# A change to a kernel

A Trainium2 kernel in Tile. Each change is traced through the code before it is run; then its result is given, and at the end why.

## The inputs

From the reference program:

~~~python
D_MODEL = 1024
BATCH = 1
SEQ = 2048
DEPTH = 1
D_MIX = D_MODEL
HEAD_DIM = 64
N_Q_HEADS = 8
N_KV_HEADS = 2
Q_PER_KV = N_Q_HEADS // N_KV_HEADS
D_ATTN = N_Q_HEADS * HEAD_DIM
D_CONV = D_MIX - D_ATTN
CONV_WIDTH = 31
WINDOW = 128
BLOCK = 128
N_BUCKETS = 32
MAX_EXACT = N_BUCKETS // 2
MAX_DISTANCE = 128
D_FF = int(math.ceil(8 * D_MODEL / 3 / 256) * 256)
EPS = 1e-6
D_Q = N_Q_HEADS * HEAD_DIM
D_KV = N_KV_HEADS * HEAD_DIM
D_IN = D_Q + 2 * D_KV + 2 * D_CONV
kernel_name = "hymba_conformer_swa_sink_hybrid"
_drawn_inputs = setup_inputs
def setup_inputs(seed: int = 0) -> dict:
    key = jax.random.key(seed)
    ks = jax.random.split(key, 20)
    f = jnp.float32
    nrm = lambda k, shp, sc: jax.random.normal(k, shp, f) * sc
    gain = lambda k, n: 1.0 + 0.05 * jax.random.normal(k, (n,), f)
    return {
        "x": jax.random.normal(ks[0], (BATCH, SEQ, D_MODEL), f),
        "mix_pre_g": gain(ks[1], D_MODEL),
        "mix_post_g": gain(ks[2], D_MODEL),
        "ffn_pre_g": gain(ks[3], D_MODEL),
        "ffn_post_g": gain(ks[4], D_MODEL),
        "w_in": nrm(ks[5], (D_MODEL, D_IN), D_MODEL ** -0.5),
        "conv_dw": nrm(ks[6], (CONV_WIDTH, D_CONV), CONV_WIDTH ** -0.5),
        "conv_dw_b": nrm(ks[7], (D_CONV,), 0.02),
        "conv_ln_g": gain(ks[8], D_CONV),
        "conv_ln_b": nrm(ks[9], (D_CONV,), 0.02),
        "w_conv_pw": nrm(ks[10], (D_CONV, D_CONV), D_CONV ** -0.5),
        "attn_sinks": nrm(ks[11], (N_Q_HEADS,), 0.5),
        "rel_bias": nrm(ks[12], (N_BUCKETS, N_Q_HEADS), 0.5),
        "w_out": nrm(ks[13], (D_MIX, D_MODEL), D_MIX ** -0.5),
        "w_gate": nrm(ks[14], (D_MODEL, D_FF), D_MODEL ** -0.5),
        "w_up": nrm(ks[15], (D_MODEL, D_FF), D_MODEL ** -0.5),
        "w_down": nrm(ks[16], (D_FF, D_MODEL), D_FF ** -0.5),
    }
def setup_inputs(seed=0):
    import zlib
    import numpy as np
    out = dict(_drawn_inputs(seed))
    spreads = {}
    factors = {'conv_ln_b': 3.676, 'attn_sinks': 8.0}
    for name, (base, spread) in spreads.items():
        noise = np.random.default_rng([zlib.crc32(name.encode()), seed]).standard_normal(out[name].shape)
        drawn = base * np.exp(spread * noise) if base else spread * noise
        out[name] = __import__('jax').numpy.asarray(drawn.astype(out[name].dtype))
    for name, factor in factors.items():
        out[name] = (out[name] * factor).astype(out[name].dtype)
    return out
~~~

## The kernel

This version passes the check below. Parts that the changes do not touch are left out, as marked.

~~~python
import math
from contextlib import ExitStack
import numpy as np
import concourse.bacc as bacc
import concourse.bass as bass
import concourse.tile as tile
from concourse import bass_utils, mybir
from concourse._compat import with_exitstack
from concourse.masks import make_identity
F32 = mybir.dt.float32
F32R = mybir.dt.float32r
BF16 = mybir.dt.bfloat16
I8 = mybir.dt.int8
I32 = mybir.dt.int32
AF = mybir.ActivationFunctionType
ALU = mybir.AluOpType
PSUM = bass.MemoryType.PSUM
DRAM = bass.MemoryType.DRAM
S = 2048
D = 1024
DFF = 2816
P = 128
T = 512
NT = S // T
KC = D // P
NF = DFF // P
TAPS = 31
HALO = TAPS - 1
EPS = 1e-6
NEG = -1e30
@with_exitstack
def layer_kernel(ctx, tc, x, xT, cols, rows, sinks, relb, onehot, w_in, w_pw, w_out, w_gate, w_up, w_down, out):
    nc = tc.nc
    ctx.enter_context(nc.allow_non_contiguous_dma(reason="broadcast and skewed constant loads"))
    cst = ctx.enter_context(tc.tile_pool(name="cst", bufs=1))
    sb = ctx.enter_context(tc.tile_pool(name="sb", bufs=1))
    ps = ctx.enter_context(tc.tile_pool(name="ps", bufs=1, space=PSUM))
    dr = ctx.enter_context(tc.tile_pool(name="dr", bufs=1, space=DRAM))
    uid = [0]
    lab = ["X0"]
    def nm(s):
        uid[0] += 1
        return f"{s}@{lab[0]}_{uid[0]}"
    BUFS = dict(x=4, p=4, wx=1, gb=2, hl=8, ql=4, chl=5, mid=6, fa=4, at=2, fc=3, glu=2, yt=1, raw=2, w=6)
    def t_(tag, shape, dt=F32):
        return sb.tile(list(shape), dt, tag=tag, name=nm(tag), bufs=BUFS[tag])
    def f4(tag, shape=(P, D)):
        return t_(tag, shape)
    def f2(tag, shape=(P, T)):
        return t_(tag, shape)
    def hl(tag):
        return t_(tag, (P, 2, T), F32R)
    def sm(n, dt=F32):
        kind = "A" if lab[0][0] == "G" else lab[0][0]
        return sb.tile([P, 8], dt, tag="sm" + kind, name=nm("sm"), bufs=16)[:, 0:n]
    def bank(tag, bufs):
        return ps.tile([P, T], F32, tag=tag, name=nm(tag), bufs=bufs)
    mm = lambda: bank("mm", 4)
    tr = lambda: bank("tr", 3)
    ct = lambda: bank("ct", 1)
# ... lines 61 to 63 left out
    def dve(op):
        def emit(*args, **kw):
# ... lines 66 to 68 left out
            elif pace["main"] is not None and pace["main"] is not pace["tied"]:
                tc.add_manual_dep(
# ... lines 71 to 78 left out
    stt = dve(nc.vector.scalar_tensor_tensor)
    vtt = dve(nc.vector.tensor_tensor)
    vts = dve(nc.vector.tensor_scalar)
    ptt = nc.gpsimd.tensor_tensor
    mat = nc.tensor.matmul
    def split_w(raw, tag):
        w = tag if not isinstance(tag, str) else hl(tag)
        act(w[:, 0], raw, AF.Copy)
        ptt(w[:, 1], raw, w[:, 0].bitcast(F32), ALU.subtract)
        return w
    def weight(src, raw=None, into=("w", "w")):
        if raw is None:
            raw = t_("raw", (P, 2, T))
            nc.sync.dma_start(raw, src)
        return [split_w(raw[:, n], into[n]) for n in range(2)]
    def kweight(src, raw=None):
        hs = weight(src.rearrange("p (a b) -> p a b", a=2), raw)
        return [(hs[k // 4][:, 0, (k % 4) * P : (k % 4 + 1) * P], hs[k // 4][:, 1, (k % 4) * P : (k % 4 + 1) * P]) for k in range(KC)]
    def rsqrt(ssq, n, mean_over):
        v = sm(n)
        y = sm(n)
        t = sm(n)
        vts(v, ssq, 1.0 / mean_over, EPS, ALU.mult, ALU.add)
        vts(y.bitcast(I32), v.bitcast(I32), 1, None, ALU.logical_shift_right)
        vts(y.bitcast(I32), y.bitcast(I32), -1, 0x5F3759DF, ALU.mult, ALU.add)
        for _ in range(3):
            vtt(t, y, y, ALU.mult)
            stt(t, v, -0.5, t, ALU.mult, ALU.mult)
            stt(y, t, 1.5, y, ALU.add, ALU.mult)
        return y
    def rsqrt_one(a, b):
        v, y, w, v64, v16, v4 = (sm(1) for _ in range(6))
        stt(v, a, EPS, b, ALU.add, ALU.add)
        vts(y.bitcast(I32), v.bitcast(I32), 1, None, ALU.logical_shift_right)
        vts(y.bitcast(I32), y.bitcast(I32), -1, 0x5F3759DF - 3 * 2**23 - 2**31, ALU.mult, ALU.add)
        for c, f in ((v64, 64.0), (v16, 16.0), (v4, 4.0)):
            vts(c, v, f, None, ALU.mult)
        for c in (v64, v16, v4):
            stt(w, y, c, y, ALU.mult, ALU.mult)
            stt(y, w, -3.0, y, ALU.add, ALU.mult)
        return y
    def three(o, pairs):
        n = 3 * len(pairs)
        i = 0
        for (sh, sl), (mh, ml) in pairs:
            for a, b in ((sh, mh), (sh, ml), (sl, mh)):
                mat(o, a, b, start=i == 0, stop=i == n - 1)
                i += 1
    ident = cst.tile([P, P], F32, name="ident")
    make_identity(nc, ident)
    NCOL = cols.shape[1]
    colt = cst.tile([P, NCOL], F32, name="colt")
# ... lines 131 to 134 left out
        xt = f4("x", (P, 2, T))
# ... lines 136 to 140 left out
    ones = cst.tile([P, 1], F32, name="ones")
# ... lines 142 to 150 left out
    lnh = cst.tile([P, 8], F32, name="lnh")
    vts(lnh, colt[:, 20:28], 0.5, None, ALU.mult)
    snk = cst.tile([P, 8], F32, name="snk")
    nc.sync.dma_start(snk, sinks.partition_broadcast(P))
    nsnk = cst.tile([P, 8], F32, name="nsnk")
    vts(nsnk, snk, -1.0, None, ALU.mult)
    mixT = dr.tile([KC, P, S], F32, name="mixT")
    h_scr = dr.tile([S, D], F32, name="h_scr")
    neg = cst.tile([P, 1], F32, name="neg")
    nc.vector.memset(neg, NEG)
    upper = cst.tile([P, P], I8, name="upper")
# ... lines 162 to 165 left out
    kz = cst.tile([P, 2, P + T], F32R, name="kz")
    nc.gpsimd.memset(kz[:, :, 0:P].bitcast(F32), 0.0)
    junk = cst.tile([P, D], BF16, name="junk")
    vtok = cst.tile([P, 5, P], F32, name="vtok")
    glu_scr = dr.tile([4, P, S], F32, name="glu_scr")
    hn_scr = dr.tile([S, D], F32, name="hn_scr")
    y_scr = dr.tile([4, P, S], F32, name="y_scr")
    qs = {}
    started = set()
    def load_x(t):
        lab[0] = f"A{t}"
        xs = []
        for i in range(4):
            xt = f4("x", (P, 2, T))
            nc.sync.dma_start(xt, xT[2 * i : 2 * i + 2, :, t * T : (t + 1) * T].rearrange("c p t -> p c t"))
            xs.append(xt)
        return [xs, sum_squares(t, xs)]
    def sum_squares(t, xs):
        lab[0] = f"A{t}"
        acc = f2("gb")
        for i in range(4):
            sq = f4("wx", (P, 2, T))
            act(sq, xs[i], AF.Square)
            for j in range(2):
                if i == 0 and j == 0:
                    continue
                (ptt if t else vtt)(acc, sq[:, 0] if i == 0 else acc, sq[:, j], ALU.add)
        return acc
    def norm_x(t, xs, acc):
        lab[0] = f"A{t}"
# ... lines 196 to 204 left out
        lab[0] = f"A{t}"
# ... lines 206 to 208 left out
        rb = f2("gb")
        act(rb, o, AF.Copy)
        yield rb
    def split_x(t, xs, rb, ks):
        lab[0] = f"A{t}"
        hn = []
# ... lines 215 to 226 left out
    def stage_a(t, hn, before_kv, hooks, post=None):
        L = f"A{t}"
        lab[0] = L
        raw0 = [w0 if t == 0 else None]
        rb = None
        def proj(u):
            w = kweight(w_in[u], raw0.pop() if raw0 else None)
            o = mm()
            three(o, [(w[k], (hn[k][:, 0], hn[k][:, 1])) for k in range(KC)])
            return o
        def step(u):
            if u in hooks:
                hooks[u]()
            lab[0] = L
# ... lines 241 to 268 left out
        lab[0] = L
# ... lines 270 to 311 left out
    def stage_b(t):
        L = f"B{t}"
# ... lines 314 to 398 left out
        live = {}
# ... lines 400 to 406 left out
    def conv_in(t, c):
        g = t_("glu", (P, 576))[:, 0 : HALO + T]
        if t == 0:
            nc.vector.memset(g[:, 0:HALO], 0.0)
            nc.sync.dma_start(g[:, HALO:], glu_scr[c, :, 0:T])
        else:
            nc.sync.dma_start(g, glu_scr[c, :, t * T - HALO : (t + 1) * T])
        y = f2("fc")
        vts(y, g[:, 0:T], dwh[:, c, 0:1], dwb[:, c : c + 1], ALU.mult, ALU.add)
        return g, y
    def turner(yt, ycs):
        def turn(c):
            b = ct()
            for s in range(4):
                nc.tensor.transpose(b[:, s * P : (s + 1) * P], ycs[c][:, s * P : (s + 1) * P], ident)
            act(yt[:, :, c * P : (c + 1) * P], b.rearrange("p (s c) -> p s c", c=P), AF.Copy)
        return turn
    def stage_taps(t):
        L = f"C{t}"
# ... lines 426 to 436 left out
    def stage_tail(t):
        L = f"C{t}"
        lab[0] = L
        yt = t_("yt", (P, 4, 4 * P))
        ycs = []
        turn = turner(yt, ycs)
        for c in range(4):
            lab[0] = L
            y = f2("fc")
            nc.sync.dma_start(y, y_scr[c, :, t * T : (t + 1) * T])
            ycs.append(y)
            turn(c)
            yield 0.5
        yield from conv_tail(t, yt)
    def stage_c(t):
        L = f"C{t}"
        lab[0] = L
        yt = t_("yt", (P, 4, 4 * P))
# ... lines 455 to 473 left out
        lab[0] = L
# ... lines 475 to 477 left out
    def conv_tail(t, yt):
        L = f"C{t}"
        lab[0] = L
# ... lines 481 to 489 left out
        lab[0] = L
# ... lines 491 to 520 left out
    def stage_x():
        lab[0] = "X0"
        rel = cst.tile([32, 8], F32, name="rel")
# ... lines 524 to 530 left out
        b_scr = dr.tile([8, P, 2 * P], F32, name="b_scr")
# ... lines 532 to 538 left out
        yield 0.1
    def ss(s):
        return slice((s % 4) * P, (s % 4 + 1) * P)
    def block_half(acc, units, n, first, L, bank_of, s0=0):
        cs = slice(n * T, (n + 1) * T)
        for i in range(len(acc)):
            s = i + s0
            lab[0] = L
            o = bank_of()
            three(o, [((a[s // 4][:, 0, ss(s)], a[s // 4][:, 1, ss(s)]), (w[:, 0], w[:, 1])) for a, w in units])
            if first:
                nc.vector.tensor_copy(acc[i][:, cs], o)
            else:
                vtt(acc[i][:, cs], acc[i][:, cs], o, ALU.add)
            yield 0.65 * len(units)
    def load_gb(row):
        gb = []
        for n in range(2):
            t = f2("gb")
            nc.sync.dma_start(t, rows[row, n * T : (n + 1) * T].partition_broadcast(P))
            gb.append(t)
        return gb
    def post_scale(acc, gb, r):
        for n in range(2):
            cs = slice(n * T, (n + 1) * T)
            stt(acc[:, cs], acc[:, cs], r, gb[n], ALU.mult, ALU.mult)
    def stage_w(w, spill, G, atag, htag, mtag, bank_of, norm=None, ready=None):
        L = f"W{w}"
        lab[0] = L
        acc = [f4(atag) for _ in range(4)]
        def acts(gi):
            aa = []
            if ready and G * gi >= 4:
                ready()
                lab[0] = L
            for c in range(G * gi, G * gi + G):
                m = f2(mtag)
                nc.sync.dma_start(m, mixT[c, :, w * T : (w + 1) * T])
                a = hl(htag)
                act(a[:, 0], m, AF.Copy)
                vtt(a[:, 1], m, a[:, 0].bitcast(F32), ALU.subtract)
                aa.append([a])
            return aa
        nxt = acts(0)
        for gi in range(KC // G):
            aa = nxt
            for n in range(2):
                lab[0] = L
                if n == 1 and gi + 1 < KC // G:
                    nxt = acts(gi + 1)
                ws = weight(w_out[2 * gi : 2 * gi + 2, :, n * T : (n + 1) * T].rearrange("c p t -> p c t"))
                yield from block_half(acc, list(zip(aa, ws)), n, gi == 0, L, bank_of)
        tail = norm_w(w, spill, acc, mtag)
        if norm:
            norm(tail)
        else:
            yield from tail
    def norm_w(w, spill, acc, mtag):
        L = f"W{w}"
        lab[0] = L
        gb = load_gb(0)
        ssq = sm(4)
# ... lines 601 to 604 left out
        for s in range(4):
            lab[0] = L
            post_scale(acc[s], gb, r[:, s : s + 1])
            r0 = w * T + s * P
            if s == (2 if mtag == "fa" else 0):
                xt = f4("wx")
                nc.sync.dma_start(xt, x[r0 : r0 + P])
                (vtt if w in WV else ptt)(acc[s], xt, acc[s], ALU.add)
            else:
                for n in range(2):
                    cs = slice(n * T, (n + 1) * T)
                    xt = f2(mtag if s == 1 else "fa")
                    nc.sync.dma_start(xt, x[r0 : r0 + P, cs])
                    (vtt if w in WV or w == 0 and s % 2 else ptt)(acc[s][:, cs], xt, acc[s][:, cs], ALU.add)
            nc.sync.dma_start(h_scr[r0 : r0 + P], acc[s])
            act(junk, acc[s], AF.Square, accum_out=ssq2[:, s : s + 1])
            yield 1.5
        lab[0] = L
        r2 = rsqrt(ssq2, 4, D)
        for s in range(4):
            act(acc[s], acc[s], AF.Copy, scale=r2[:, s : s + 1])
            if spill:
                r0 = w * T + s * P
                nc.sync.dma_start(hn_scr[r0 : r0 + P], acc[s])
        yield 0.1
        hns[w] = acc
    hns = {}
    def load_cols(w, k, tag):
        t = f2(tag, (P, 4, P))
        nc.sync.dma_start(t, hn_scr[w * T : (w + 1) * T, k * P : (k + 1) * P].rearrange("(s p) c -> p s c", p=P))
        return t
    def split_f(x, w):
        act(w[:, 0], x, AF.Copy)
        return w
    def lo(x, w, on_pool):
        (ptt if on_pool else vtt)(w[:, 1], x, w[:, 0].bitcast(F32), ALU.subtract)
    OPTAG = {
        0: dict(B11=["x"] * 4, B21=["hl"] * 4, T1=["hl"] * 4, T2=["ql"] * 4, T3=["p"] * 4,
                T4=["yt", "yt", "mid", "mid"], B22=["mid"] * 4),
        2: dict(B11=["ql"] * 4, B21=["mid"] * 4, T1=["hl"] * 4, T2=["hl"] * 4, T3=["p"] * 4,
                T4=["yt", "yt", "mid", "mid"], B22=["x"] * 4),
    }
    COLTAG = {0: ["fa"] * 4, 2: ["fc", "at", "fc", "at"]}
    def turned(w, k, bank_of, tag):
        c = load_cols(w, k, tag)
        b = bank_of()
        for s in range(4):
            nc.tensor.transpose(b[:, s * P : (s + 1) * P], c[:, s], ident)
        return b
    def op_tile(ws, ops, n, k, spare):
        tag = OPTAG[ws[0]][n][k]
        if tag == "yt":
            if "yt" not in spare:
                spare["yt"] = t_("yt", (P, 2, 2, T), F32R)
            w = spare["yt"][:, k]
        else:
            w = hl(tag)
        ops.setdefault(n, []).append(w)
        return w
    def stage_h_plain(ws, ops, n, w, off):
        L = f"H{ws[0]}"
        for k in range(4):
            lab[0] = L
            b = turned(w, k + off, tr, COLTAG[ws[0]][k])
            g = g_ffn[:, k + off : k + off + 1]
            o = op_tile(ws, ops, n, k, {})
            act(o[:, 0], b, AF.Copy, scale=g)
            stt(o[:, 1], b, g, o[:, 0].bitcast(F32), ALU.mult, ALU.subtract)
            yield 2.0
    def stage_h_sums(ws, ops):
        L = f"H{ws[0]}"
        spare = {}
        for k in range(4):
            lab[0] = L
            ct_ = COLTAG[ws[0]]
            g1, g2 = g_ffn[:, k : k + 1], g_ffn[:, k + 4 : k + 5]
            b11 = turned(ws[0], k, ct, ct_[0])
            b12 = turned(ws[1], k, tr, ct_[1])
            b22 = turned(ws[1], k + 4, tr, ct_[2])
            b21 = turned(ws[0], k + 4, tr, ct_[3])
            r = t_("chl", (P, 2, T))
            t = t_("chl", (P, 2, T))
            act(r[:, 0], b11, AF.Copy, scale=g1)
            act(r[:, 1], b12, AF.Copy, scale=g1)
            yield 1.5
            lab[0] = L
            stt(r[:, 0], b12, g1, r[:, 0], ALU.mult, ALU.subtract)
            stt(t[:, 0], b22, g2, r[:, 0], ALU.mult, ALU.subtract)
            stt(r[:, 1], b22, g2, r[:, 1], ALU.mult, ALU.subtract)
            stt(t[:, 1], b21, g2, t[:, 0], ALU.mult, ALU.subtract)
            yield 2.5
            for n, x in (("T1", r[:, 0]), ("T2", t[:, 0]), ("T3", r[:, 1]), ("T4", t[:, 1])):
                lab[0] = L
                o = op_tile(ws, ops, n, k, spare)
                act(o[:, 0], x, AF.Copy)
                lo(x, o, n != "T2")
                yield 0.8
    STEPS = [("A", "A11", "B11"), ("C", "S1", "T1"), ("B", "S2", "T2"), ("A", "A12", "B21"),
             ("B", "S3", "T3"), ("C", "S4", "B22"), ("B", "A22", "T4")]
    MATS = [(src, pr) for pr in range(NF // 2) for src in (w_gate, w_up)]
    def product(o, w, op, first):
        n = 0
        for k in range(4):
            ks = slice(k * P, (k + 1) * P)
            for a, b in ((0, 0), (0, 1), (1, 0)):
                mat(o, w[:, a, ks], op[k][:, b], start=first and n == 0, stop=n == 11, skip_group_check=not first)
                n += 1
    def stage_pre(ws, ops, mid, keep):
        L = f"F{ws[0]}"
        raws = {}
        wops = {}
        def loads(m):
            if m < PRE:
                lab[0] = L
                src, pr = MATS[m]
                raws[m] = t_("raw", (P, 2, T))
                nc.sync.dma_start(raws[m], src[2 * pr].rearrange("p (a b) -> p a b", a=2))
        def split(q):
            m, i = divmod(q, 2)
            if m < PRE:
                lab[0] = L
                wops[q] = split_f(raws[m][:, i], hl("w"))
                lo(raws[m][:, i], wops[q], i == 1)
                if i == 1:
                    loads(m + 2)
        loads(0)
        loads(1)
        for q in range(2):
            split(q)
        sg = None
        for m in range(PRE):
            started.add(f"P{ws[0]}.{m}")
            gate = MATS[m][0] is w_gate
            lab[0] = L
            split(2 * m + 2)
            u = t_("chl", (P, 2, T))
            o = mm()
            product(o, wops.pop(2 * m), ops["B11"], True)
            act(u[:, 0], o, AF.Copy)
            nc.sync.dma_start(keep[m], u[:, 0])
            yield 2.76
            split(2 * m + 3)
            lab[0] = L
            o = mm()
            product(o, wops.pop(2 * m + 1), ops["B21"], True)
            v = u[:, 1]
            vtt(v, u[:, 0], o, ALU.add)
            if gate:
                act(v, v, AF.Silu)
                sg = v
            else:
                vtt(v, v, sg, ALU.mult)
                nc.sync.dma_start(mid[0, MATS[m][1]], v)
            yield 2.76
    def stage_p1(ws, ops, mid, keep):
        L = f"F{ws[0]}"
        raws = {}
# ... lines 762 to 765 left out
        def loads(m):
            if m < len(MATS):
                lab[0] = L
                src, pr = MATS[m]
                r0 = t_("raw", (P, 2, T))
                nc.sync.dma_start(r0, src[2 * pr].rearrange("p (a b) -> p a b", a=2))
                r1 = t_("chl", (P, 2, T))
                nc.sync.dma_start(r1, src[2 * pr + 1].rearrange("p (a b) -> p a b", a=2))
                raws[m] = dict(A11=r0[:, 0], A12=r0[:, 1], A21=r1[:, 0], A22=r1[:, 1])
        def sums(m):
            if m < len(MATS):
                lab[0] = L
                r = raws[m]
                s12 = t_("chl", (P, 2, T))
                r["S1"], r["S2"] = s12[:, 0], s12[:, 1]
                vtt(r["S1"], r["A21"], r["A22"], ALU.add)
                vtt(r["S2"], r["S1"], r["A11"], ALU.subtract)
                s34 = t_("chl", (P, 2, T))
                r["S3"], r["S4"] = s34[:, 0], s34[:, 1]
                vtt(r["S3"], r["A11"], r["A21"], ALU.subtract)
                vtt(r["S4"], r["A12"], r["S2"], ALU.subtract)
        wops = {}
        kept = {}
        def split(q):
            if q < len(todo):
                m, j, i, n = todo[q]
                lab[0] = L
                wops[q] = split_f(raws[m][STEPS[i][1]], hl("w"))
                lo(raws[m][STEPS[i][1]], wops[q], i in POOL_LO)
        def fetch(m):
            if m < PRE:
                lab[0] = L
                kept[m] = f2("gb")
                nc.sync.dma_start(kept[m], keep[m])
        loads(0)
        sums(0)
# ... lines 802 to 806 left out
        for q, (m, j, i, nst) in enumerate(todo):
# ... lines 808 to 840 left out
            else:
# ... lines 842 to 848 left out
                else:
                    s = sg.pop(i)
                    vtt(s, s, v, ALU.mult)
                    blocks[i] = s
                    if i in (3, 4, 6):
                        nc.sync.dma_start(mid[{3: 0, 4: 4, 6: 1}[i], pr], s)
                    if i == 5:
                        a11, a22, a21 = blocks[3], blocks[4], s
                        for to, o_, p_, op, q_ in ((5, a22, a21, ALU.add, a22), (3, a21, a11, ALU.subtract, a21),
                                                   (2, a11, a22, ALU.subtract, a11)):
                            ptt(o_, p_, q_, op)
                            nc.sync.dma_start(mid[to, pr], o_)
                    if i == 6:
                        ptt(s, s, blocks[3], ALU.subtract)
                        nc.sync.dma_start(mid[6, pr], s)
            if j == nst - 4:
                sums(m + 1)
# ... lines 866 to 870 left out
    def stage_tsums(td):
        L = "G0"
        for pr in range(NF // 2):
            lab[0] = L
            b = [f2("fc"), f2("fc"), f2("fc"), t_("glu", (P, 576))[:, 0:T]]
            for i, (f, n) in enumerate(((0, 0), (0, 1), (1, 0), (1, 1))):
                nc.sync.dma_start(b[i], w_down[2 * pr + f, :, n * T : (n + 1) * T])
            yield 8
            b11, b12, b21, b22 = b
            for to, o, p_, q_ in ((0, b11, b12, b11), (2, b12, b22, b12), (1, b22, b22, b11), (3, b21, b21, b22)):
                lab[0] = L
                vtt(o, p_, q_, ALU.subtract)
                nc.sync.dma_start(td[to, pr], o)
                yield 6
    def stage_down(ams, td):
        L = "G0"
        lab[0] = L
        npr = NF // 2
        banks = [tr(), tr(), tr(), ct(), mm(), mm(), mm(), mm()]
        steps = [(ty, pr) for ty in range(7) for pr in range(npr)]
        raws, opsd = {}, {}
        def source(ty, pr):
            if ty in (0, 1, 6):
                n = ty == 6
                return w_down[2 * pr + (ty > 0), :, n * T : (n + 1) * T]
            return td[{2: 1, 3: 2, 4: 3, 5: 0}[ty], pr]
        def load(i):
            if i < len(steps):
                lab[0] = L
                ty, pr = steps[i]
                ra = t_("chl", (P, 2, T))
                for g in range(2):
                    nc.sync.dma_start(ra[:, g], ams[g][ty, pr])
                rb = f2("fa")
                nc.sync.dma_start(rb, source(ty, pr))
                raws[i] = ra, rb
        def split(i):
            if i < len(steps):
                lab[0] = L
                ra, rb = raws.pop(i)
                b = split_f(rb, hl("w"))
                lo(rb, b, False)
                a = []
                for g in range(2):
                    w = split_f(ra[:, g], hl("hl"))
                    lo(ra[:, g], w, g == 1)
                    a.append(w)
                opsd[i] = a, b
        def chain(i, b, start, stop):
            a, w = opsd[i]
            ah, al = a[b // 4][:, 0, ss(b)], a[b // 4][:, 1, ss(b)]
            for z, (p_, q_) in enumerate(((ah, w[:, 0]), (ah, w[:, 1]), (al, w[:, 0]))):
                mat(banks[b], p_, q_, start=start and z == 0, stop=stop and z == 2, skip_group_check=True)
        kept = {}
        def home(name, tag, b):
            if (name, b // 2) not in kept:
                kept[name, b // 2] = f4(tag, (P, 2, T))
            return kept[name, b // 2][:, b % 2]
        def copy(b, out, src):
            if b % 2:
                act(out, src, AF.Copy)
            else:
                nc.vector.tensor_copy(out, src)
        ssq_e = sb.tile([P, 8], F32, tag="sse", name=nm("sse"), bufs=1)
        def after(ty, b):
            lab[0] = L
            o = banks[b]
            if ty == 0:
                copy(b, home("u1", "ql", b), o)
            elif ty == 1:
                nc.vector.tensor_copy(home("c11", "x", b), o)
                act(o, home("u1", "ql", b), AF.Copy)
                if b % 2:
                    del kept["u1", b // 2]
                    lf.add(f"Y{b}", scale_even(b // 2))
            elif ty == 2:
                copy(b, home("x2", "ql", b), o)
            elif ty == 3:
                vtt(home("p7", "mid", b), o, home("x2", "ql", b), ALU.subtract)
            elif ty == 4:
                nc.vector.tensor_copy(home("c21", "p", b), o)
                act(o, home("x2", "ql", b), AF.Copy)
            elif ty == 5:
                c22 = home("p7", "mid", b)
                vtt(c22, c22, o, ALU.add)
                if b % 2:
                    lf.add(f"O{b}", finish_odd(b // 2))
        gbs = []
        def scale_even(h):
            lab[0] = L
            if not gbs:
                gbs.extend(load_gb(1))
            for b in (2 * h, 2 * h + 1):
                c = home("c11", "x", b)
                act(junk[:, 0:T], c, AF.Square, scale=D**-0.5, accum_out=ssq_e[:, b : b + 1])
                ptt(c, c, gbs[0], ALU.mult)
                yield 4.0
                lab[0] = L
        def rows_of(b, odd):
            r0 = (2 * (b // 4) + odd) * T + (b % 4) * P
            return slice(r0, r0 + P)
        def finish_odd(h):
            lab[0] = L
            ssq = sm(4)
            for j in range(2):
                b = 2 * h + j
                for n, c in enumerate((home("c21", "p", b), home("p7", "mid", b))):
                    act(junk[:, 0:T], c, AF.Square, scale=D**-0.5, accum_out=ssq[:, 2 * n + j : 2 * n + j + 1])
                    ptt(c, c, gbs[n], ALU.mult)
                yield 2.0
                lab[0] = L
            vtt(ssq[:, 0:2], ssq[:, 0:2], ssq[:, 2:4], ALU.add)
            r = rsqrt(ssq[:, 0:2], 2, 1)
            for j in range(2):
                b = 2 * h + j
                ht = f4("wx")
                nc.sync.dma_start(ht, h_scr[rows_of(b, 1)])
                for n, c in enumerate((home("c21", "p", b), home("p7", "mid", b))):
                    cs = slice(n * T, (n + 1) * T)
                    stt(c, c, r[:, j : j + 1], ht[:, cs], ALU.mult, ALU.add)
                    nc.sync.dma_start(out[rows_of(b, 1), cs], c)
                yield 2.0
                lab[0] = L
        LAST = 4
        nn = len(steps) - LAST
        for i in range(3):
            load(i)
        split(0)
        for i in range(nn):
            ty, pr = steps[i]
            load(i + 3)
            split(i + 1)
            for b in range(8):
                lab[0] = L
                chain(i, b, ty == 0 and pr == 0, pr == npr - 1)
                if pr == npr - 1:
                    after(ty, b)
                yield 0.69
            del opsd[i]
        load(len(steps) - 1)
        for i in range(nn + 1, len(steps)):
            split(i)
        hts = {}
        def load_h(b):
            if b < 8:
                hts[b] = f4("chl")
                nc.sync.dma_start(hts[b], h_scr[rows_of(b, 0)])
        load_h(0)
        load_h(1)
        for grp in ([0, 1], [2, 3], [4, 5], [6], [7]):
            ng = len(grp)
            lab[0] = L
            ssq = sm(4)
            for j, b in enumerate(grp):
                lab[0] = L
                for i in range(nn, len(steps)):
                    chain(i, b, False, i == len(steps) - 1)
                act(junk[:, 0:T], banks[b], AF.Square, scale=D**-0.5, accum_out=ssq[:, j : j + 1])
                yield 2.76
            lab[0] = L
            es = ssq_e[:, grp[0] : grp[0] + ng]
            if ng == 1:
                r = rsqrt_one(ssq[:, 0:1], es)
            else:
                vtt(ssq[:, 0:ng], ssq[:, 0:ng], es, ALU.add)
                r = rsqrt(ssq[:, 0:ng], ng, 1)
            for j, b in enumerate(grp):
                g = f2("fa")
                stt(g, banks[b], r[:, j : j + 1], gbs[1], ALU.mult, ALU.mult)
                (vtt if b == 7 else ptt)(g, g, hts[b][:, T:], ALU.add)
                nc.sync.dma_start(out[rows_of(b, 0), T:], g)
                c = home("c11", "x", b)
                stt(c, c, r[:, j : j + 1], hts[b][:, 0:T], ALU.mult, ALU.add)
                nc.sync.dma_start(out[rows_of(b, 0), 0:T], c)
                load_h(b + 2)
    class Lane:
        def __init__(self, rate, lag):
            self.lag = lag
            self.rate = rate
            self.rates = {}
            self.items = []
            self.credit = 0.0
            self.done = set()
            self.hold = lambda: False
        def add(self, name, gen, needs=None):
            self.items.append((name, gen, needs))
        def pump(self, dt):
# ... lines 1058 to 1060 left out
            while self.items and self.credit > 0:
# ... lines 1062 to 1075 left out
                tc.cur_priority = p0
                paced[0] = False
        def until(self, name):
            while name not in self.done:
                assert self.items, name
                n, gen, needs = self.items[0]
                assert not needs or needs(), n
                for c in gen:
                    assert c is not None
                self.done.add(n)
                self.items.pop(0)
    RC0, RC1, RC2, RC3, RW0, RW, RB, LC = 0.8, 0.8, 0.33, 0.6, 1.7, 0.9, 0.8, 100
    NWARM = 18
    CJ = 22
    YT = 5
    HZ = 6
    HY = 10
    YC = 3
    YP = 0.5
    YL = 12
    AHEAD = 3
    PRE = 14
    POOL_LO = (3, 6)
    WV = [1, 2, 3]
    PRE_S0, PRE_S2 = 6, 6
    H1, H2, H3, H4 = 0, 4, 7, 11
    lb = Lane(RB, 0)
    lc = Lane(RC0, LC)
    lw = Lane(RW0, 0)
    lf = Lane(1.2, 0)
    lh = Lane(1.2, 0)
    lanes = [lb, lc, lw, lf, lh]
    lc.rates = {"C0": RC0, "C1": RC1, "T2": RC2, "T3": RC2}
    lw.rates = {"W0": RW0, "C2": 1.2, "C3": RW, "TS": 1.0}
    def run(gen):
        for c in gen:
            for lane in lanes:
                lane.pump(c)
    def mark(gen, name):
        for c in gen:
            yield c
            started.add(name)
    lb.add("X", stage_x(), lambda: 1 in xa)
    lw.add("W0", stage_w(0, True, 2, "x", "hl", "fa", mm), lambda: "A3" in started and "C0" in lc.done)
    TGA = [["hl"] * 8, ["mid"] * 4 + ["hl"] * 4] * 2
    xa = {}
    warm = mm()
    for _ in range(NWARM):
# ... lines 1124 to 1132 left out
            def h1(t=t + 1):
                xa[t] = load_x(t)
            def h2(t=t + 1):
                xa[t].append(norm_x(t, *xa[t]))
                next(xa[t][2])
            def h3(t=t + 1):
                xa[t][2] = next(xa[t][2])
            def h4(t=t + 1):
                hn_a[t] = split_x(t, xa[t][0], xa[t][2], range(4))
# ... lines 1142 to 1149 left out
    mids = [dr.tile([7, NF // 2, P, T], F32, name=f"mids{i}") for i in range(2)]
    td = dr.tile([4, NF // 2, P, T], F32, name="td")
    keeps = [dr.tile([PRE, P, T], F32, name=f"keeps{i}") for i in range(2)]
    ws, ops = (0, 1), {}
    for n, off in (("B11", 0), ("B21", 4)):
        lh.add(n, stage_h_plain(ws, ops, n, 0, off))
    run(stage_w(1, True, 2, "mid", "hl", "at", mm, norm=lambda g: lh.add("N1", g)))
    lc.hold = lambda: "N1" not in lh.done
    lb.until("B3")
    lh.until("B21")
    lh.add("S0", stage_h_sums(ws, ops), lambda: f"P0.{PRE_S0}" in started)
    lh.add("H0", stage_h_plain(ws, ops, "B22", 1, 4))
    run(stage_pre(ws, ops, mids[0], keeps[0]))
    run(stage_p1(ws, ops, mids[0], keeps[0]))
    lc.until("T2")
    lc.rates["T3"] = RC3
    for t in (2, 3):
        lw.add(f"C{t}", stage_tail(t), lambda t=t: f"T{t}" in lc.done)
    ws, ops = (2, 3), {}
    run(stage_w(2, True, 2, "mid", "hl", "at", mm, norm=lambda g: lh.add("N2", g), ready=lambda: lw.until("C2")))
    for n, off in (("B11", 0), ("B21", 4)):
        lh.add("2" + n, stage_h_plain(ws, ops, n, 2, off))
    def c3():
        lc.until("T3")
        lw.until("C3")
    run(stage_w(3, True, 2, "x", "hl", "at", mm, norm=lambda g: lh.add("N3", g), ready=c3))
    lh.until("2B21")
    lh.add("S2", stage_h_sums(ws, ops), lambda: f"P2.{PRE_S2}" in started)
    lh.add("H2", stage_h_plain(ws, ops, "B22", 3, 4))
    lw.add("TS", stage_tsums(td))
    run(stage_pre(ws, ops, mids[1], keeps[1]))
    run(stage_p1(ws, ops, mids[1], keeps[1]))
    lw.until("TS")
    run(stage_down(mids, td))
def _bucket_onehot():
    d = np.arange(P)
    df = np.maximum(d, 1).astype(np.float32)
    large = 16 + (np.log(df / np.float32(16)) / np.float32(math.log(8)) * np.float32(16)).astype(np.int32)
    bucket = np.where(d < 16, d, np.minimum(large, 31))
    oh = np.zeros((32, 2 * P), np.float32)
    i = np.arange(2 * P - 1)
    oh[bucket[(P - 1 - i) % P], i] = 1.0
    return oh
def kernel(x, mix_pre_g, mix_post_g, ffn_pre_g, ffn_post_g, w_in, conv_dw, conv_dw_b,
# ... lines 1194 to 1201 left out
    rows = cc(np.stack([f(mix_post_g), f(ffn_post_g)]))
# ... lines 1203 to 1210 left out
    def kblocks(w):
        n = w.shape[1] // P
        return cc(w.reshape(-1, P, n, P).transpose(2, 1, 0, 3).reshape(n, P, -1))
# ... lines 1214 to 1231 left out
    aps = [nc.dram_tensor(n, a.shape, F32, kind="ExternalInput").ap() for n, a in args]
    out = nc.dram_tensor("out", (S, D), F32, kind="ExternalOutput").ap()
# ... lines 1234 to 1239 left out
~~~

## The check

Each version is built for the chip and then run in the instruction-level simulator with its race detector on. The run must end, and the outputs must be finite and agree with the reference within bounds. A version can fail by a data race, a semaphore race, a deadlock, NaN or inf, wrong values, a read of memory that it has not written, or a refusal by the build. The simulator fills memory that was never written with NaN and refuses most reads of bytes that still belong to an earlier tile. Tile gives a tile its slot at its first write; tiles of one tag take their slots in the order in which the code first writes them, while other ready work may be reordered; a deadlock over slots is found when the kernel is built.

## Change 1, to the kernel above

~~~diff
--- before.py
+++ after.py
@@ -613,7 +613,7 @@
             else:
                 for n in range(2):
                     cs = slice(n * T, (n + 1) * T)
-                    xt = f2(mtag if s == 1 else "fa")
+                    xt = f2(mtag if s == 1 or w > 1 else "fa")
                     nc.sync.dma_start(xt, x[r0 : r0 + P, cs])
                     (vtt if w in WV or w == 0 and s % 2 else ptt)(acc[s][:, cs], xt, acc[s][:, cs], ALU.add)
             nc.sync.dma_start(h_scr[r0 : r0 + P], acc[s])
@@ -641,8 +641,8 @@
     OPTAG = {
         0: dict(B11=["x"] * 4, B21=["hl"] * 4, T1=["hl"] * 4, T2=["ql"] * 4, T3=["p"] * 4,
                 T4=["yt", "yt", "mid", "mid"], B22=["mid"] * 4),
-        2: dict(B11=["ql"] * 4, B21=["mid"] * 4, T1=["hl"] * 4, T2=["hl"] * 4, T3=["p"] * 4,
-                T4=["yt", "yt", "mid", "mid"], B22=["x"] * 4),
+        2: dict(B11=["ql"] * 4, B21=["mid"] * 4, T1=["hl"] * 4, T2=["hl"] * 4, T3=["x"] * 4,
+                T4=["yt", "yt", "mid", "mid"], B22=["p"] * 4),
     }
     COLTAG = {0: ["fa"] * 4, 2: ["fc", "at", "fc", "at"]}
     def turned(w, k, bank_of, tag):
@@ -791,7 +791,7 @@
                 m, j, i, n = todo[q]
                 lab[0] = L
                 wops[q] = split_f(raws[m][STEPS[i][1]], hl("w"))
-                lo(raws[m][STEPS[i][1]], wops[q], i in POOL_LO)
+                lo(raws[m][STEPS[i][1]], wops[q], ws[0] and i in POOL_LO)
         def fetch(m):
             if m < PRE:
                 lab[0] = L
@@ -856,10 +856,10 @@
                         a11, a22, a21 = blocks[3], blocks[4], s
                         for to, o_, p_, op, q_ in ((5, a22, a21, ALU.add, a22), (3, a21, a11, ALU.subtract, a21),
                                                    (2, a11, a22, ALU.subtract, a11)):
-                            ptt(o_, p_, q_, op)
+                            (ptt if ws[0] else vtt)(o_, p_, q_, op)
                             nc.sync.dma_start(mid[to, pr], o_)
                     if i == 6:
-                        ptt(s, s, blocks[3], ALU.subtract)
+                        (ptt if ws[0] else vtt)(s, s, blocks[3], ALU.subtract)
                         nc.sync.dma_start(mid[6, pr], s)
             if j == nst - 4:
                 sums(m + 1)
@@ -872,23 +872,45 @@
         L = "G0"
         for pr in range(NF // 2):
             lab[0] = L
-            b = [f2("fc"), f2("fc"), f2("fc"), t_("glu", (P, 576))[:, 0:T]]
+            wx = f4("wx", (P, 2, T))
+            b = [wx[:, 0], wx[:, 1], f2("gb"), f2("gb")]
             for i, (f, n) in enumerate(((0, 0), (0, 1), (1, 0), (1, 1))):
                 nc.sync.dma_start(b[i], w_down[2 * pr + f, :, n * T : (n + 1) * T])
-            yield 8
+            yield 3
             b11, b12, b21, b22 = b
             for to, o, p_, q_ in ((0, b11, b12, b11), (2, b12, b22, b12), (1, b22, b22, b11), (3, b21, b21, b22)):
                 lab[0] = L
                 vtt(o, p_, q_, ALU.subtract)
                 nc.sync.dma_start(td[to, pr], o)
-                yield 6
-    def stage_down(ams, td):
-        L = "G0"
+                yield 1
+    def finish(L, gb, jobs):
+        lab[0] = L
+        n_ = len(jobs)
+        ssq = sm(4)
+        for j, (rows_, halves) in enumerate(jobs):
+            for n in range(2):
+                act(junk[:, 0:T], halves[n], AF.Square, scale=D**-0.5, accum_out=ssq[:, 2 * n + j : 2 * n + j + 1])
+                ptt(halves[n], halves[n], gb[n], ALU.mult)
+            yield 2.0
+            lab[0] = L
+        vtt(ssq[:, 0:n_], ssq[:, 0:n_], ssq[:, 2 : 2 + n_], ALU.add)
+        r = rsqrt(ssq[:, 0:n_], n_, 1)
+        for j, (rows_, halves) in enumerate(jobs):
+            ht = f4("wx")
+            nc.sync.dma_start(ht, h_scr[rows_])
+            for n in range(2):
+                cs = slice(n * T, (n + 1) * T)
+                stt(halves[n], halves[n], r[:, j : j + 1], ht[:, cs], ALU.mult, ALU.add)
+                nc.sync.dma_start(out[rows_, cs], halves[n])
+            yield 2.0
+            lab[0] = L
+    def stage_p2(ws, am, td, last=False):
+        L = f"G{ws[0]}"
         lab[0] = L
         npr = NF // 2
-        banks = [tr(), tr(), tr(), ct(), mm(), mm(), mm(), mm()]
+        banks = [mm() for _ in range(4)]
         steps = [(ty, pr) for ty in range(7) for pr in range(npr)]
-        raws, opsd = {}, {}
+        rawa, rawb, opsd = {}, {}, {}
         def source(ty, pr):
             if ty in (0, 1, 6):
                 n = ty == 6
@@ -898,27 +920,24 @@
             if i < len(steps):
                 lab[0] = L
                 ty, pr = steps[i]
-                ra = t_("chl", (P, 2, T))
-                for g in range(2):
-                    nc.sync.dma_start(ra[:, g], ams[g][ty, pr])
-                rb = f2("fa")
-                nc.sync.dma_start(rb, source(ty, pr))
-                raws[i] = ra, rb
+                rawa[i] = f2("fa")
+                nc.sync.dma_start(rawa[i], am[ty, pr])
+                if pr % 2 == 0:
+                    rb = t_("mid", (P, 2, T))
+                    for j in range(min(2, npr - pr)):
+                        nc.sync.dma_start(rb[:, j], source(ty, pr + j))
+                        rawb[i + j] = rb[:, j]
         def split(i):
             if i < len(steps):
                 lab[0] = L
-                ra, rb = raws.pop(i)
-                b = split_f(rb, hl("w"))
-                lo(rb, b, False)
-                a = []
-                for g in range(2):
-                    w = split_f(ra[:, g], hl("hl"))
-                    lo(ra[:, g], w, g == 1)
-                    a.append(w)
+                b = split_f(rawb[i], hl("w" if last else "hl"))
+                lo(rawb.pop(i), b, False)
+                a = split_f(rawa[i], hl("hl"))
+                lo(rawa.pop(i), a, False)
                 opsd[i] = a, b
         def chain(i, b, start, stop):
             a, w = opsd[i]
-            ah, al = a[b // 4][:, 0, ss(b)], a[b // 4][:, 1, ss(b)]
+            ah, al = a[:, 0, ss(b)], a[:, 1, ss(b)]
             for z, (p_, q_) in enumerate(((ah, w[:, 0]), (ah, w[:, 1]), (al, w[:, 0]))):
                 mat(banks[b], p_, q_, start=start and z == 0, stop=stop and z == 2, skip_group_check=True)
         kept = {}
@@ -926,72 +945,59 @@
             if (name, b // 2) not in kept:
                 kept[name, b // 2] = f4(tag, (P, 2, T))
             return kept[name, b // 2][:, b % 2]
-        def copy(b, out, src):
+        def copy(b, o, src):
             if b % 2:
-                act(out, src, AF.Copy)
+                act(o, src, AF.Copy)
             else:
-                nc.vector.tensor_copy(out, src)
-        ssq_e = sb.tile([P, 8], F32, tag="sse", name=nm("sse"), bufs=1)
+                nc.vector.tensor_copy(o, src)
+        sse = sm(4) if last else None
+        gbs = []
+        def rows_of(b, odd):
+            r0 = ws[odd] * T + b * P
+            return slice(r0, r0 + P)
+        def scale_even(h):
+            for b in (2 * h, 2 * h + 1):
+                lab[0] = L
+                c = home("c11", "x", b)
+                act(junk[:, 0:T], c, AF.Square, scale=D**-0.5, accum_out=sse[:, b : b + 1])
+                ptt(c, c, gbs[0], ALU.mult)
+                yield 4.0
         def after(ty, b):
             lab[0] = L
             o = banks[b]
             if ty == 0:
-                copy(b, home("u1", "ql", b), o)
+                copy(b, home("u1", "p", b), o)
             elif ty == 1:
                 nc.vector.tensor_copy(home("c11", "x", b), o)
-                act(o, home("u1", "ql", b), AF.Copy)
+                act(o, home("u1", "p", b), AF.Copy)
                 if b % 2:
                     del kept["u1", b // 2]
-                    lf.add(f"Y{b}", scale_even(b // 2))
             elif ty == 2:
-                copy(b, home("x2", "ql", b), o)
+                copy(b, home("x2", "p", b), o)
             elif ty == 3:
-                vtt(home("p7", "mid", b), o, home("x2", "ql", b), ALU.subtract)
+                vtt(home("p7", "x", b), o, home("x2", "p", b), ALU.subtract)
+                if b == 3:
+                    gbs.extend(load_gb(1))
+                if b == 3 and last:
+                    for h in range(2):
+                        lf.add(f"Y{h}", scale_even(h))
             elif ty == 4:
                 nc.vector.tensor_copy(home("c21", "p", b), o)
-                act(o, home("x2", "ql", b), AF.Copy)
+                act(o, home("x2", "p", b), AF.Copy)
+                if b % 2:
+                    del kept["x2", b // 2]
             elif ty == 5:
-                c22 = home("p7", "mid", b)
+                c22 = home("p7", "x", b)
                 vtt(c22, c22, o, ALU.add)
                 if b % 2:
-                    lf.add(f"O{b}", finish_odd(b // 2))
-        gbs = []
-        def scale_even(h):
-            lab[0] = L
-            if not gbs:
-                gbs.extend(load_gb(1))
-            for b in (2 * h, 2 * h + 1):
-                c = home("c11", "x", b)
-                act(junk[:, 0:T], c, AF.Square, scale=D**-0.5, accum_out=ssq_e[:, b : b + 1])
-                ptt(c, c, gbs[0], ALU.mult)
-                yield 4.0
-                lab[0] = L
-        def rows_of(b, odd):
-            r0 = (2 * (b // 4) + odd) * T + (b % 4) * P
-            return slice(r0, r0 + P)
-        def finish_odd(h):
-            lab[0] = L
-            ssq = sm(4)
-            for j in range(2):
-                b = 2 * h + j
-                for n, c in enumerate((home("c21", "p", b), home("p7", "mid", b))):
-                    act(junk[:, 0:T], c, AF.Square, scale=D**-0.5, accum_out=ssq[:, 2 * n + j : 2 * n + j + 1])
-                    ptt(c, c, gbs[n], ALU.mult)
-                yield 2.0
-                lab[0] = L
-            vtt(ssq[:, 0:2], ssq[:, 0:2], ssq[:, 2:4], ALU.add)
-            r = rsqrt(ssq[:, 0:2], 2, 1)
-            for j in range(2):
-                b = 2 * h + j
-                ht = f4("wx")
-                nc.sync.dma_start(ht, h_scr[rows_of(b, 1)])
-                for n, c in enumerate((home("c21", "p", b), home("p7", "mid", b))):
-                    cs = slice(n * T, (n + 1) * T)
-                    stt(c, c, r[:, j : j + 1], ht[:, cs], ALU.mult, ALU.add)
-                    nc.sync.dma_start(out[rows_of(b, 1), cs], c)
-                yield 2.0
-                lab[0] = L
-        LAST = 4
+                    lf.add(f"O{ws[0]}.{b}", finish(L, gbs, [
+                        (rows_of(j, 1), (home("c21", "p", j), home("p7", "x", j))) for j in (b - 1, b)]))
+            elif not last:
+                copy(b, home("c12", "p", b), o)
+                if b % 2:
+                    lf.add(f"E{ws[0]}.{b}", finish(L, gbs, [
+                        (rows_of(j, 0), (home("c11", "x", j), home("c12", "p", j))) for j in (b - 1, b)]))
+        LAST = 4 if last else 0
         nn = len(steps) - LAST
         for i in range(3):
             load(i)
@@ -1000,24 +1006,26 @@
             ty, pr = steps[i]
             load(i + 3)
             split(i + 1)
-            for b in range(8):
+            for b in range(4):
                 lab[0] = L
                 chain(i, b, ty == 0 and pr == 0, pr == npr - 1)
                 if pr == npr - 1:
                     after(ty, b)
                 yield 0.69
             del opsd[i]
+        if not last:
+            return
         load(len(steps) - 1)
         for i in range(nn + 1, len(steps)):
             split(i)
         hts = {}
         def load_h(b):
-            if b < 8:
+            if b < 4:
                 hts[b] = f4("chl")
                 nc.sync.dma_start(hts[b], h_scr[rows_of(b, 0)])
         load_h(0)
         load_h(1)
-        for grp in ([0, 1], [2, 3], [4, 5], [6], [7]):
+        for grp in ([0, 1], [2], [3]):
             ng = len(grp)
             lab[0] = L
             ssq = sm(4)
@@ -1028,7 +1036,7 @@
                 act(junk[:, 0:T], banks[b], AF.Square, scale=D**-0.5, accum_out=ssq[:, j : j + 1])
                 yield 2.76
             lab[0] = L
-            es = ssq_e[:, grp[0] : grp[0] + ng]
+            es = sse[:, grp[0] : grp[0] + ng]
             if ng == 1:
                 r = rsqrt_one(ssq[:, 0:1], es)
             else:
@@ -1037,7 +1045,7 @@
             for j, b in enumerate(grp):
                 g = f2("fa")
                 stt(g, banks[b], r[:, j : j + 1], gbs[1], ALU.mult, ALU.mult)
-                (vtt if b == 7 else ptt)(g, g, hts[b][:, T:], ALU.add)
+                (vtt if b == 3 else ptt)(g, g, hts[b][:, T:], ALU.add)
                 nc.sync.dma_start(out[rows_of(b, 0), T:], g)
                 c = home("c11", "x", b)
                 stt(c, c, r[:, j : j + 1], hts[b][:, 0:T], ALU.mult, ALU.add)
@@ -1084,7 +1092,7 @@
                     assert c is not None
                 self.done.add(n)
                 self.items.pop(0)
-    RC0, RC1, RC2, RC3, RW0, RW, RB, LC = 0.8, 0.8, 0.33, 0.6, 1.7, 0.9, 0.8, 100
+    RC0, RC1, RC2, RC3, RW0, RW, RB, LC = 0.8, 0.8, 0.3, 0.6, 1.7, 0.9, 0.8, 100
     NWARM = 18
     CJ = 22
     YT = 5
@@ -1097,16 +1105,17 @@
     PRE = 14
     POOL_LO = (3, 6)
     WV = [1, 2, 3]
-    PRE_S0, PRE_S2 = 6, 6
+    PRE_S0, PRE_S2 = 6, 2
     H1, H2, H3, H4 = 0, 4, 7, 11
     lb = Lane(RB, 0)
     lc = Lane(RC0, LC)
     lw = Lane(RW0, 0)
     lf = Lane(1.2, 0)
     lh = Lane(1.2, 0)
-    lanes = [lb, lc, lw, lf, lh]
+    lt = Lane(1.2, 0)
+    lanes = [lb, lc, lw, lf, lh, lt]
     lc.rates = {"C0": RC0, "C1": RC1, "T2": RC2, "T3": RC2}
-    lw.rates = {"W0": RW0, "C2": 1.2, "C3": RW, "TS": 1.0}
+    lw.rates = {"W0": RW0, "C2": RW, "W2": RW, "C3": RW, "W3": RW}
     def run(gen):
         for c in gen:
             for lane in lanes:
@@ -1165,22 +1174,19 @@
     lc.rates["T3"] = RC3
     for t in (2, 3):
         lw.add(f"C{t}", stage_tail(t), lambda t=t: f"T{t}" in lc.done)
+        lw.add(f"W{t}", stage_w(t, True, 2, "mid", "ql", "at", tr))
     ws, ops = (2, 3), {}
-    run(stage_w(2, True, 2, "mid", "hl", "at", mm, norm=lambda g: lh.add("N2", g), ready=lambda: lw.until("C2")))
     for n, off in (("B11", 0), ("B21", 4)):
-        lh.add("2" + n, stage_h_plain(ws, ops, n, 2, off))
-    def c3():
-        lc.until("T3")
-        lw.until("C3")
-    run(stage_w(3, True, 2, "x", "hl", "at", mm, norm=lambda g: lh.add("N3", g), ready=c3))
-    lh.until("2B21")
+        lw.add(n, stage_h_plain(ws, ops, n, 2, off))
+    lt.add("TS", stage_tsums(td))
+    run(stage_p2((0, 1), mids[0], td))
+    lw.until("B21")
     lh.add("S2", stage_h_sums(ws, ops), lambda: f"P2.{PRE_S2}" in started)
     lh.add("H2", stage_h_plain(ws, ops, "B22", 3, 4))
-    lw.add("TS", stage_tsums(td))
     run(stage_pre(ws, ops, mids[1], keeps[1]))
+    lf.until("E0.3")
     run(stage_p1(ws, ops, mids[1], keeps[1]))
-    lw.until("TS")
-    run(stage_down(mids, td))
+    run(stage_p2(ws, mids[1], td, True))
 def _bucket_onehot():
     d = np.arange(P)
     df = np.maximum(d, 1).astype(np.float32)
~~~

### Trace

1. Hunks in order.
 - `norm_w`: for w > 1 the residual pieces use tag "at" (2 slots) instead of "fa".
 - `OPTAG[2]`: T3 moves to "x" and B22 to "p".
 - `stage_p1`: some Pool subtracts move to Vector when `ws[0]` is 0.
 - `stage_tsums`: tiles become one "wx" and two "gb"; yields are 3 and 1.
 - `finish` is new; `stage_down` becomes `stage_p2`, with four mm banks, operands in "fa", "mid" and "hl" (one of them in "w" when `last`), and homes in "p" and "x".
 - Rates change: RC2, PRE_S2, `lw.rates`, new lane `lt`.
 - Schedule: C2, W2, C3, W3, B11, B21 go on `lw`, TS on `lt`, all beside `run(stage_p2((0, 1), mids[0], td))`; the last p2 follows the second `stage_p1`.

2. Operand legality. The moved Vector ops read and write SBUF tiles. `ptt` in `finish` and `scale_even` touches homes and gb, all SBUF. PSUM banks are read by Scalar and Vector only, one PSUM tensor input each: `vtt(home("p7"...), o, home("x2"...))`. The Trainium skill's PSUM page bars GpSimd from PSUM, and no `ptt` names a bank. Legal.

3. Is `td` written before p2 reads it? TS costs 3 + 4 = 7 per pr, at rate 1.2. Main yields 4 × 0.69 = 2.76 a step, hence about 3.3 credit a step. ty 2 starts at step 22, loaded at i = 19 with about 63 credit; pr 0 and 1 need 14. The last, pr 10, is loaded at i = 29, about 96 credit against 77. Writes come first in code, so the DRAM dependency orders them.

4. Does `rawb` hold every index? pr 0, 2, ..., 10 load j up to `min(2, npr - pr)`; pr 10 loads one. With last, nn = 73, so steps 73 to 76 are pr 7 to 10 of ty 6; the loop reaches `load(75)` and `load(len(steps) - 1)` adds 76. Step 74 is pr 8 and also supplies 75. Each key exists before its split.

5. Accumulator state. ty 0 starts a bank with `start=True`; later types add on. u1, c11 and the copied c11-u1 arithmetic follow the former order per bank; four row blocks replace eight, with `rows_of` using `ws[odd] * T + b * P`. For (2,3), b = 3, odd: 3·512 + 384 = 1920 to 2048. In range.

6. Are "p" and "x" enough? p: u1 two, x2 two, then c21 two reuse u1's, c12 two reuse x2's, both deleted from `kept` and last used at ty 1 and ty 4. x: c11 two, p7 two. No home waits on a `finish`. For ws (2,3), T3 in x and B22 in p are queued after these homes and wait for finishes already independent of them.

7. TS against W2's norm: could "wx" and "gb" cross? Suppose gb_N, then TS's wx, gb, gb, then norm's wx. TS's wx waits on its own b22 in gb, which waits on the last `post_scale`. That `post_scale(acc[3], gb, ...)` needs acc and r only, not the norm's wx. Reordering lets it go, as far as the printed lines show; `dve`'s added dependency is left out.

8. Now the gb tiles of p2. `if b == 3: gbs.extend(load_gb(1))` at ty 3 takes both gb slots. They are released only after the last `ptt(halves[n], halves[n], gb[n], ALU.mult)` of E0.3, which reads c12, copied from banks at ty 6. So anything later in gb order waits for the end of p2's matmuls. Does W3's `load_gb(0)` come before or after? gbs is emitted at step 43, main time about 121, where lw has about 0.9 × 121 = 109 credit.
 - lw's cost: C2 is 4 × 0.5 + X, with X for the left-out conv_tail; W2's body is 4 × 2 × 4 × 1.3 = 41.6, its norm 6.1; C3 again 2 + X, W3's body 41.6.
 - W3's `load_gb` therefore stands at 93.3 + 2X credit, behind gbs once X is above about 8. The pointwise convolution alone is 512 by 512 over 512 columns in three-product form, 48 matmuls; at the printed price of 2.76 per 12 matmuls that is about 11. X is not printed, so this is likely, not certain.

9. Does W3 waiting on gbs harm p2? W3's `acc = [f4(atag) ...]` holds four of six "mid" slots until its norm ends. p2's `rb = t_("mid", (P, 2, T))` cycles through the other two, which alone is live: W3 merely waits.

10. Next in lw is `stage_h_plain` B11 ("ql") and then B21, whose `op_tile` takes "mid" ×4, by `B21=["mid"] * 4`. If these are emitted before p2's last rb, they stand ahead of it in the mid order. W3 ends at 99.4 + 2X credit, B11 adds 8. With X = 15 that is about 137 at rate 0.9, main time about 152 or less. p2's last rb is emitted near i = 73, main time about 204. So B21 gets in first for X up to about 38.
 - C3's condition `f"T{t}" in lc.done` could delay this; stage_taps and pump are left out.

11. Follow the cycle. B21's four mids must be first written before the next rb. Four slots are W3's acc; B21 k = 0 can take a freed rb slot. k = 1 loads through COLTAG "at", behind W3's norm pieces `f2(mtag if s == 1 or w > 1 else "fa")`, six of them over two slots, each held for an add after `post_scale`, which needs gb. k = 2 and 3 also lack slots until W3's acc goes. B21 tiles are held at least until `stage_pre`, later. The next rb waits for B21, B21 for W3's norm, W3's norm for gbs, gbs for E0.3, E0.3 for ty 6, ty 6 for that rb. Every link is a slot or a data dependency, so reordering of ready work does not open it.

12. Correction to the alternative: with small X, W3's gb tiles precede gbs, and gbs waits only for W3's norm, which does not need p2. With a very late C3, B21 is emitted by `lw.until("B21")` after all rb's, and the circle does not form either. `finish` wx loads behind the norm's wx are harmless, since all `ptt` reads of gb come before `ht`.

13. Remaining places. `lf.until("E0.3")` names an item that `after` adds for b = 3. In the last p2, O2.3 is queued after step 65 with about 30 main units, or 36 credit, left against 16 for O2.1 and O2.3. `sse` is one of 16 small slots. Whether conv_tail takes mm banks, all four held by p2, is left out.

14. Weighing. Values, indices and operand rules hold. The one serious place is the hold of gb by `gbs` from ty 3 to the end, with B21's mids queued ahead of p2's rb. It depends on left-out yields, but the plausible range falls inside the window. The forecast is a deadlock over slots found by the build, with a pass possible if the lane's pace falls outside the window.

Verdict before the run: it deadlocks (chance of passing: 45 in 100).

### Result

The version deadlocked.

~~~text
DeadlockException: Deadlock detected!
Tile wx@G0_2097_12248 (needed by I-12249, InstDMACopy from kernel.py::900) is waiting for a slot of tag 'wx' of pool 'sb' (bufs=1); all of that tag's slots are held by wx@W3_2033_11925.
Tile gb@W3_2026_11898 (needed by I-11899, InstDMACopy from kernel.py::558) is waiting for a slot of tag 'gb' of pool 'sb' (bufs=2); all of that tag's slots are held by gb@G0_1920_11300, gb@G0_1921_11302.
Tile at@W3_2043_11976 (needed by I-11977, InstDMACopy from kernel.py::617) is waiting for a slot of tag 'at' of pool 'sb' (bufs=2); all of that tag's slots are held by at@W3_2038_11952, at@W3_2039_11955.
Tile raw@F2_2185_12763 (needed by I-12764, InstDMACopy from kernel.py::721) is waiting for a slot of tag 'raw' of pool 'sb' (bufs=2); all of that tag's slots are held by raw@F2_2158_12620, raw@F2_2169_12687.
Tile w@F2_2171_12705 (needed by I-12706, InstActivation from kernel.py::637) is waiting for a slot of tag 'w' of pool 'sb' (bufs=6); all of that tag's slots are held by w@F2_2150_12581, w@F2_2151_12584, w@F2_2153_12589, w@F2_2157_12617, w@F2_2165_12665, w@F2_2168_12684.
Tile fc@H2_2174_12724 (needed by I-12725, InstDMACopy from kernel.py::634) is waiting for a slot of tag 'fc' of pool 'sb' (bufs=3); all of that tag's slots are held by fc@H2_2067_12102, fc@H2_2077_12151, fc@H2_2090_12209.
Tile fa@G0_2118_12378 (needed by I-12379, InstDMACopy from kernel.py::924) is waiting for a slot of tag 'fa' of pool 'sb' (bufs=4); all of that tag's slots are held by fa@G0_2086_12194, fa@G0_2099_12268, fa@G0_2106_12307, fa@G0_2115_12358.
Tile mm@F2_2155_12593 (needed by I-12594, InstMatmult from kernel.py::710) is waiting for a slot of tag 'mm' of pool 'ps' (bufs=4); all of that tag's slots are held by mm@G0_1494_9154, mm@G0_1495_9155, mm@G0_1496_9156, mm@G0_1497_9157.
If the tiles on a line above must be live at the same time, raise bufs= for their tag or give some of them another tag.
[cut]
~~~

## Trying a fix

Step 11 found this. The printed links are `gb@W3_2026` waiting on `gbs` (`gb@G0_1920`, `gb@G0_1921`), and `at@W3_2043` behind `at@W3_2038` and `at@W3_2039`. No mid line is printed. Loading `gbs` under "glu", which TS vacated, removes W3's wait on E0.3.

~~~diff
--- before.py
+++ after.py
@@ -552,8 +552,8 @@
                 vtt(acc[i][:, cs], acc[i][:, cs], o, ALU.add)
             yield 0.65 * len(units)
-    def load_gb(row):
+    def load_gb(row, tag="gb"):
         gb = []
         for n in range(2):
-            t = f2("gb")
+            t = f2(tag)
             nc.sync.dma_start(t, rows[row, n * T : (n + 1) * T].partition_broadcast(P))
             gb.append(t)
@@ -978,5 +978,5 @@
                 vtt(home("p7", "x", b), o, home("x2", "p", b), ALU.subtract)
                 if b == 3:
-                    gbs.extend(load_gb(1))
+                    gbs.extend(load_gb(1, "glu"))
                 if b == 3 and last:
                     for h in range(2):
~~~

W3's norm can now finish beside `stage_p2`, freeing its mids for B21 while rb keeps two slots. Tag "glu" has two slots of 576 columns, enough for two gains of 512, and no space is added. The risk is left-out T3 or conv_tail code using "glu" after ty 3; T3 precedes C3 and W3, so it is likely done. Later faults around S2 and the last `stage_p2` could have been hidden. Chance of passing: 77 in 100.

The patched version passed the check.

The run confirms that moving `gbs` to "glu" clears the deadlock and that the check finds no second fault; it was not run on a chip. The patch removes a link that both step 11's circle and the one below share, so the pass does not tell them apart. The patch cures the fault: it keeps the overlap and adds no wait on "gb". It rests on a guess that left-out T3 and `conv_tail` code leaves "glu" free. The one edited load serves both products, so no other place is left.

## Why change 1 failed

The rule comes from the check: tiles of one tag are first written in code order. A tag held whole therefore stops each later tile of it, in every lane.

A shorter circle than step 11's also closes, without "mid". E0.3 starts with `act(junk[:, 0:T], halves[n], AF.Square, ...)`, and W3's norm has an earlier `act(junk, acc[s], AF.Square, ...)`. Tile tracks writes after writes, so E0.3's follows W3's. W3's needs `post_scale`, hence gb. E0.3's `ptt` overwrites what its act reads, so it comes later still, and only after it are the `gbs` slots free. Step 9's "W3 merely waits" is thus false here: even with B21 emitted later, the circle would stand.

Before the change, `run(stage_w(3, ...))` and the later stages came first, and `stage_down` loaded its gammas after every W norm.

On a chip. The build stops while the instructions are being ordered, so no program exists and nothing reaches a chip.

The trace in hindsight. Step 8 decided it: `gbs` came before W3's gb.

Step 11, "B21 k = 0 can take a freed rb slot", is likely false. B11's k = 1 needs "at" behind W3's pieces, and later "tr" banks must follow its bank, so B21's k = 0 stalls too. Three held H2 "fc" tiles fit that.

Step 12 offers a very late C3 as a way out, which likely fails. `lw.until("B21")` would emit W3's norm while E0.3, added only at the last step, is still queued on `lf`. W3's writes of `junk` would again come first, and the circle through `junk` would close.

Steps 8 and 10 rested on X, from the left-out `conv_tail`, and on the unseen `pump`. The result settles that W3's gb fell behind `gbs`; the "mid" link is not printed. The lines for `fa@G0_2118` and `mm@F2_2155` do show that the first `stage_p2` stopped with operands unsplit and its four banks still held. That fits step 11's circle; the circle through `junk` alone would let its matmuls finish. The trace overlooked `junk`, which ties the two lanes without it.

To carry over. When a stage that holds a tag's whole set of slots to its end is made to run beside a lane using that tag, follow what the lane's stalled tiles hold. Check whether the stage's later tiles, or its writes to a shared scratch tile, queue behind them.
